# A change to a kernel

A Trainium2 kernel in raw Bass. Each change is traced through the code before it is run; then its result is given, and at the end why.

## The inputs

From the reference program:

~~~python
D_MODEL = 1024
BATCH = 1
SEQ = 256
DEPTH = 2
D_FF = 2816
GDN_HEADS = 8
GDN_DK = 128
GDN_DV = 128
GDN_CONV = 4
CHUNK = 64
CNV_CH = 1024
CNV_K = 31
W_Q = GDN_HEADS * GDN_DK
W_K = GDN_HEADS * GDN_DK
W_V = GDN_HEADS * GDN_DV
W_Z = GDN_HEADS * GDN_DV
W_BETA = GDN_HEADS
W_A = GDN_HEADS
W_GLU = 2 * CNV_CH
W_GATE = 2 * D_MODEL
SPLITS = [int(s) for s in np.cumsum([W_Q + W_K + W_V, W_Z, W_BETA, W_A, W_GLU])]
P_IN = W_Q + W_K + W_V + W_Z + W_BETA + W_A + W_GLU + W_GATE
RMS_EPS = 1e-6
LN_EPS = 1e-5
DEPTH_2 = 1
MLSTM_HEADS = 4
MLSTM_HEAD_DIM = 256
MLSTM_WIDTH = MLSTM_HEADS * MLSTM_HEAD_DIM
MLSTM_CHUNK = 128
N_GATE_COLS = 4 * MLSTM_HEADS
LRU_WIDTH = D_MODEL
LRU_BLOCKS = 8
LRU_BLOCK_DIM = LRU_WIDTH // LRU_BLOCKS
LRU_C = 8.0
CONV_WIDTH = 4
CONV_PAD = (2, 1)
PEER_HEADS = 8
PEER_N_KEYS = 128
PEER_N_EXPERTS = PEER_N_KEYS * PEER_N_KEYS
PEER_QUERY_DIM = 256
PEER_HALF = PEER_QUERY_DIM // 2
PEER_TOPK = 16
PEER_TOKEN_BLOCK = 128
EPS = 1e-6
def setup_inputs(seed=0):
    out = dict(first_inputs(seed))
    for name, value in second_inputs(seed + 1).items():
        if name != "x":
            out[name + "_2"] = value
    return out
def setup_inputs(seed=0):
    import zlib
    import numpy as np
    out = dict(_drawn_inputs(seed))
    spreads = {}
    factors = {'ffn1_norm_post': 2.688,
     'gdn_norm_w': 2.934,
     'ffn2_norm_pre': 3.137,
     'ffn2_norm_post': 4.137,
     'norm1_g_2': 3.819,
     'mlstm_conv_b_2': 5.119,
     'mlstm_norm_g_2': 50.59,
     'lru_b_r_2': 22.921,
     'lru_b_i_2': 8.0,
     'norm2_g_2': 22.379,
     'final_norm_g_2': 7.942}
    for name, (base, spread) in spreads.items():
        noise = np.random.default_rng([zlib.crc32(name.encode()), seed]).standard_normal(out[name].shape)
        drawn = base * np.exp(spread * noise) if base else spread * noise
        out[name] = __import__('jax').numpy.asarray(drawn.astype(out[name].dtype))
    for name, factor in factors.items():
        out[name] = (out[name] * factor).astype(out[name].dtype)
    return out
~~~

## The kernel

This version passes the check below. Parts that the changes do not touch are left out, as marked.

~~~python
from itertools import islice
import numpy as np
import concourse.bass as bass
from concourse import mybir
F32 = mybir.dt.float32
F32R = mybir.dt.float32r
I32 = mybir.dt.int32
U32 = mybir.dt.uint32
ALU = mybir.AluOpType
ACT = mybir.ActivationFunctionType
AX = mybir.AxisListType
P = 128
NT = 256
KT = 8
LAYERS = 2
D_FF = 2816
FF = D_FF // 256
RMS_EPS, LN_EPS = 1e-6, 1e-5
LOWEST = -3.0e38
SLOTS, BANKS, HIGHS, AHEAD = 6, 3, 4, 2
# ... lines 21 to 26 left out
    def by(self, ins, *key):
        self.n += self.unit
        assert self.value.get(key, None if self.counted else self.n) == self.n, key
        self.value[key] = self.n
        ins.then_inc(self.sem, self.unit)
    def at(self, *key):
        return self.sem, self.value[key] if self.counted else 0
# ... lines 34 to 36 left out
    def wait_ge(self, sem, value):
        if self.passed.get(sem.num, 0) < value:
            self.eng.wait_ge(sem, value)
            self.passed[sem.num] = value
# ... lines 41 to 52 left out
        self.high, self.low = s("weights_high"), s("weights_low")
        self.rest = s("weights_rest_by_pool")
        self.used = s("weights_used")
        self.x_high, self.x_low = s("operand_high"), s("operand_low")
# ... lines 57 to 60 left out
        self.turned, self.columns = s("turned"), s("param_columns")
        self.gain_in = [s(f"gain_row_in{i}", 16) for i in range(3)]
        self.y_half, self.squares_act, self.gained, self.mean = (
            s(n) for n in ("y_half_full", "squares_by_act", "squares_by_dve", "norm_mean"))
        self.std, self.inverse, self.diagonal, self.row, self.factor = (
            s(n) for n in ("norm_root", "norm_inverse", "norm_diagonal", "norm_row", "norm_factor_row"))
        self.x_turned, self.plain_act, self.plain_dve = s("residual_turned"), s("operand_by_act"), s("operand_by_dve")
        self.added_dve = s("residual_added")
# ... lines 69 to 85 left out
        self.dotted, self.gelu, self.weighed, self.diag, self.summed_v, self.taken = (
            s(n) for n in ("u_dotted", "expert_gelu", "expert_weighed", "diagonals", "expert_sum", "expert_sum_added"))
# ... lines 88 to 96 left out
        self.free = [[] for _ in range(8)]
    def bank_free(self, b):
        for sem, value in self.free[b]:
            self.pe.wait_ge(sem, value)
FFN_ORDER = [("gate", 0), ("up", 0), ("gate", 1), ("out", 0), ("up", 1)]
# ... lines 102 to 106 left out
        self.first, self.n = {}, 0
# ... lines 108 to 116 left out
        self.first[key] = self.n
        self.n += n
RING = Ring()
def columns(w, layer, col):
# ... lines 121 to 127 left out
def halves(t):
    return [t[:, :, q * P:(q + 1) * P] for q in range(2)]
class Pair:
    def __init__(self, hi, lo):
        self.hi, self.lo = hi, lo
class LayerParams:
# ... lines 134 to 136 left out
        self.cols = sb(f"param_cols{l}", [P, 97])
# ... lines 138 to 141 left out
    def gain(self, i):
        return self.cols[:, 8 * i:8 * i + 8]
class Memory:
    GLU_A, GLU_G, QKV, Z, GATES, TILES = 0, 8, 16, 40, 48, 64
# ... lines 146 to 149 left out
        self.bank = [nc.alloc_psum_tensor(f"bank{b}", [P, 512], F32) for b in range(2)]
# ... lines 151 to 157 left out
        at = lambda name, tiles, address: nc.alloc_sbuf_tensor_at(name, [P, tiles, NT], F32R, offset=address)
        tile = NT * 4
        self.low = [at(f"weights_low{s}", KT, self.ring_at + s * KT * tile) for s in range(SLOTS)]
        self.ones, self.ident, self.upto, self.from_ = (sb(n, [P, P]) for n in ("ones", "ident", "mask_s_le_t", "mask_s_ge_t"))
# ... lines 162 to 170 left out
        self.stat_ = sb("stat", [P, NT])
        self.eps = sb("rms_eps", [P, 16])
        self.sums, self.factors = sb("square_sums", [P, 8]), sb("norm_factors", [P, 4])
        self.stat = self.stat_[:, :]
        proj_at = self.next_address()
        self.proj = sb("proj", [P, self.TILES, NT])
        self.high = [at(f"weights_high{s}", KT, proj_at + (8 + s * KT) * tile) for s in range(HIGHS)]
# ... lines 178 to 185 left out
        self.x_tok, self.y_tok, self.spare_tok, self.operand_tok = (by_token(a) for a in (self.x, self.y, self.spare, self.operand))
        self.gain_row = [flat(self.proj[:, 48 + 4 * i:52 + 4 * i, :]) for i in range(3)]
        self.split_x = Pair(at("operand_hi", KT, operand_at), at("operand_lo", KT, operand_at + KT * tile))
# ... lines 189 to 194 left out
        self.rows = sb("param_rows", [P, 4, P])
# ... lines 196 to 208 left out
        self.bias = sb("gate_bias", [4, 4])
# ... lines 210 to 223 left out
class PeerMemory:
    def __init__(self, m):
        G = GROUP
        rows = flat(m.proj[:, :, :]).rearrange("p (s d) -> p s d", s=2 * G)
        first = RING.first["peer_q", 2]
# ... lines 229 to 232 left out
        self.gain = flat(m.operand[:, 4:8, :])
# ... lines 234 to 237 left out
        self.scratch, self.x_tok = m.spare_tok, m.x_tok
# ... lines 239 to 243 left out
        self.pairs = m.conv[:, 18, :]
        self.match = m.conv[:, 19, :].rearrange("p (a b) -> p a b", a=16)
        tables, at = flat(m.conv[:, 20:22, :]), [0]
# ... lines 247 to 259 left out
def sync_load(X, m, S, b, src, dst=None):
    s = b % SLOTS
    if b >= SLOTS:
        X.sp.wait_ge(*S.used.at(b - SLOTS))
    S.loaded[s].by(X.sync.dma_start(m.raw[s][:, :, :] if dst is None else dst, src), b)
def tensor_block(X, m, S, b, x, ready, bank):
    t, raw = X.tensor, m.raw[b % SLOTS]
    X.bank_free(bank)
    X.pe.wait_ge(*S.loaded[b % SLOTS].at(b))
    for q in range(2):
        out = m.bank[bank][:, q * NT:(q + 1) * NT]
        for k in range(KT):
            if q == 0 and k % 2 == 0 and ready:
                X.pe.wait_ge(*ready[k // 2])
            ins = t.matmul(out, raw[:, k, q * P:(q + 1) * P], x[:, k, :], start=(k == 0), stop=(k == KT - 1))
    S.used.by(ins, b)
def scalar_round(X, m, S, b, high, read_by=None):
    X.act.wait_ge(*S.loaded[b % SLOTS].at(b))
    if read_by is not None:
        X.act.wait_ge(*S.used.at(read_by))
    for q in range(2):
        S.high.by(X.scalar.copy(halves(high)[q], halves(m.raw[b % SLOTS])[q]), b, q)
def ffn_high(m, stage, i):
    return m.high[(i + (len(FFN_ORDER) if stage == ("ffn1", 1) else 0)) % HIGHS]
# ... lines 284 to 291 left out
MIX_BLOCKS = 32
def mix_high(m, l, i):
    return m.high[1 + (i + l) % 3]
# ... lines 295 to 298 left out
def pool_mix_rest(X, m, S, l, i):
    b = RING.first["glu", l] + i
    for q in range(2):
        X.pool.wait_ge(*S.high.at(b, q))
        S.rest.by(X.gpsimd.tensor_tensor(halves(m.low[b % SLOTS])[q], halves(m.raw[b % SLOTS])[q],
                                         halves(mix_high(m, l, i))[q].bitcast(F32), ALU.subtract), b, q)
def out_high(m, i):
    return [m.late_high[0], m.high[0], m.high[1], m.high[2], m.high[3], m.late_high[0], m.late_high[1], m.high[2]][i]
def scalar_out_round(X, m, S, l, i, halves_=(0, 1)):
    b = RING.first["gdn_o", l] + i
    high = out_high(m, i)
    X.act.wait_ge(*S.loaded[b % SLOTS].at(b))
    for q in halves_:
        S.high.by(X.scalar.copy(halves(high)[q], halves(m.raw[b % SLOTS])[q]), b, q)
def vector_out_rest(X, m, S, l, i, halves_=(0, 1)):
    b = RING.first["gdn_o", l] + i
    for q in halves_:
        X.dve.wait_ge(*S.high.at(b, q))
# ... lines 317 to 321 left out
def vector_split(X, m, S, stage, i):
    if i < len(FFN_ORDER):
        b = RING.first[stage] + i
        for q in range(2):
            X.dve.wait_ge(*S.high.at(b, q))
# ... lines 327 to 330 left out
def tensor_three(X, out, w_hi, w_lo, x_hi, x_lo, start, stop, skip=False):
# ... lines 332 to 335 left out
def tensor_split_block(X, m, S, b, high, low, x, ready=(), bank=None):
    bank = b % BANKS if bank is None else bank
    X.bank_free(bank)
    for q in range(2):
        X.pe.wait_ge(*low.at(b, q))
        hi, lo = halves(high)[q], halves(m.low[b % SLOTS])[q]
        for k in range(KT):
            if q == 0 and k % 2 == 0 and ready:
                X.pe.wait_ge(*ready[k // 2])
# ... lines 345 to 355 stand in the diff
    first = RING.first[stage]
    for b in range(first, first + n):
        tensor_block(X, m, S, b, x, ready if b == first else (), b % BANKS)
        X.free[b % BANKS] = [out.at(b)]
        yield
def scalar_take_block(X, m, S, b, dst):
    X.act.wait_ge(*S.used.at(b))
    S.out_act.by(X.scalar.copy(dst, m.two(b % BANKS)), b)
def scalar_blocks(X, m, S, stage, n, tile0):
    first = RING.first[stage]
# ... lines 366 to 369 left out
    for _ in steps:
# ... lines 371 to 387 left out
    S.const_pool.by(g.affine_select(out=m.pick[:, :, :], in_=m.pick[:, :, :], compare_op=ALU.is_equal, fill=0.0,
                                    base=0, pattern=[[-1, 16], [0, P]], channel_multiplier=1), "masks")
    g.iota(xor, pattern=[[1, P]], base=0, channel_multiplier=0)
    S.const_pool.by(g.iota(srow, pattern=[[0, P]], base=0, channel_multiplier=1), "iota")
def vector_constants(X, m, S):
    v, w = X.vector, X.dve
    xor, srow = m.conv[:, 0, 0:P].bitcast(I32), m.conv[:, 0, P:2 * P].bitcast(I32)
    tmp = m.conv[:, 1, 0:P].bitcast(I32)
    w.wait_ge(*S.const_pool.at("iota"))
    S.const_dve.by(v.tensor_tensor(xor, xor, srow, ALU.bitwise_xor), "xor")
    w.wait_ge(*S.const_dve.at("xor"))
    for l in range(7):
        S.const_dve.by(v.tensor_scalar(tmp, xor, l, None, ALU.logical_shift_right), "shift", l)
        w.wait_ge(*S.const_dve.at("shift", l))
        S.const_dve.by(v.tensor_scalar(m.level[:, l, :], tmp, 1.0, None, ALU.is_equal), "bit", l)
        w.wait_ge(*S.const_dve.at("bit", l))
        S.const_dve.by(v.tensor_tensor(m.level[:, l, :], m.level[:, l, :], m.upto[:, :], ALU.mult), "level", l)
    S.const_dve.by(v.tensor_scalar(m.beyond[:, :], m.upto[:, :], 1.0, 1e30, ALU.subtract, ALU.mult), "beyond")
    w.wait_ge(*S.const_dve.at("beyond"))
def sync_input(X, m, S, io):
    S.x_in.by(X.sync.dma_start(m.x_tok, io["x"][0].rearrange("(t p) c -> p t c", p=P)), 0)
GAIN_ROWS = {"post1": 0, "post": 1, "post2": 2}
def sync_gain_row(X, m, S, io, n):
    stage, l = n
# ... lines 412 to 431 left out
def sync_block_params(X, m, S, io):
    sp = X.sync
    rows = lambda a: a[0:1].rearrange("o (k c) -> (o k) c", c=P) if len(a.shape) == 2 else a[0:1].rearrange("o t (k c) -> (o t k) c", c=P)
    X.sp.wait_ge(*S.turned.at("params", LAYERS - 1))
# ... lines 436 to 439 left out
        at = 0
# ... lines 441 to 447 left out
    S.params.by(sp.dma_start(m.bias[:, 3:4], io["b_gates_2"][0:1, 12:16].rearrange("o h -> h o")), 2, "last")
def param_rows(m, l):
    if l < LAYERS:
        L = m.layer[l]
        return [(97, L.cols[:, :]), (96, L.gdn_w[:, :]), (128, L.dw_w[:, 0:128]), (120, L.dw_w[:, 128:248])]
    return [(104, m.block_w[:, 0:104]), (48, m.block_w[:, 104:152])]
def tensor_params(X, m, S, l):
    t = X.tensor
    X.pe.wait_ge(*S.params.at(l, "last"))
    every = param_rows(m, l)
    for i, (n, cols) in enumerate(every):
        X.bank_free(4 + i)
        ins = t.transpose(m.bank[4 + i][:, 0:n], m.rows[0:n, i, :], m.ident[0:n, 0:n])
        X.free[4 + i] = [S.columns.at(l)]
    S.turned.by(ins, "params", l)
def vector_params(X, m, S, l):
    v = X.vector
    X.dve.wait_ge(*S.turned.at("params", l))
    for i, (n, cols) in enumerate(param_rows(m, l)):
        ins = v.tensor_copy(cols, m.bank[4 + i][:, 0:n])
    S.columns.by(ins, l)
    if l < LAYERS:
        X.dve.wait_ge(*S.columns.at(l))
        for i in (1, 5):
            ins = v.tensor_scalar(m.layer[l].gain(i), m.layer[l].gain(i), 0.5, None, ALU.mult)
        S.columns.by(ins, l, "halved")
def columns_at(S, l):
    return S.columns.at(l, "halved") if l < LAYERS else S.columns.at(l)
def part(h, d):
    return h, slice(d * 512, d * 512 + 512)
def y_part(m, h, d):
# ... lines 479 to 536 stand in the diff
        X.pe.wait_ge(*S.diagonal.at(n, h))
        ins = X.tensor.matmul(m.bank[3][:, h * P:(h + 1) * P], m.ones[:, :], m.stat[:, h * P:(h + 1) * P], start=True, stop=True)
# ... lines 539 to 546 stand in the diff
def scalar_sqrt_table(X, m, n):
    X.scalar.activation(m.eps[:, n + 1:n + 2], m.eps[:, 0:1], ACT.Sqrt)
def tensor_keep_going(X, m, n, bank=2):
    X.bank_free(bank)
    for _ in range(n):
# ... lines 552 to 561 stand in the diff
        for q in range(2):
            k = 2 * i + q
            out, rows = m.bank[b][:, q * NT + h * P:q * NT + (h + 1) * P], m.x_tok[:, h, k * P:(k + 1) * P]
            if scaled:
                ins = X.tensor.matmul(out, rows, m.stat[:, h * P:(h + 1) * P], start=True, stop=True)
            else:
# ... lines 568 to 578 stand in the diff
            X.free[4 + 2 * h + d] = [S.gained.at(n, h, d), S.squares_act.at(n, h, d)]
def scalar_high(X, m, S, n, first, gain):
# ... lines 581 to 591 stand in the diff
        S.x_low.by(ins, n, i)
def split_taken(X, S, n, first):
    for i, b in enumerate(turn_banks(first)):
        X.free[b] = [S.plain_act.at(n, i) if n[0] == "mix" else S.x_low.at(n, i)]
def split_at(S, n):
    return [S.x_low.at(n, i) for i in range(4)]
def scalar_plain(X, m, S, n, first, gain, out, pairs, split=False):
    banks = turn_banks(first)
    for i in pairs:
        X.act.wait_ge(*S.x_turned.at(n, i))
        if split:
            X.act.wait_ge(*S.x_low.at(n, i))
# ... lines 604 to 606 left out
def vector_plain(X, m, S, n, first, gain, out, pairs):
    banks = turn_banks(first)
# ... lines 609 to 617 left out
        X.free[b] = [plain_at(S, n)[i]]
def vector_rest_of(X, S, n, i, split, src):
    X.dve.wait_ge(*S.x_high.at(n, i))
# ... lines 621 to 624 left out
        at = slice(h * P, (h + 1) * P)
# ... lines 626 to 632 left out
def sync_ffn(X, m, S, stage, l, w_in, w_out, blocks=range(len(FFN_ORDER))):
    for i in blocks:
        what, j = FFN_ORDER[i]
        b = RING.first[stage] + i
        if what == "out":
            sync_load(X, m, S, b, w_out[l:l + 1, j * 256:(j + 1) * 256, :].rearrange("o (k p) c -> p (o k) c", p=P),
                      wide(m.raw[b % SLOTS]))
        else:
            sync_load(X, m, S, b, columns(w_in, l, j * 256 + (D_FF if what == "up" else 0)))
def pre_norm_of(stage):
# ... lines 643 to 649 stand in the diff
        s = b % SLOTS
        if i == 1:
            tensor_factor_row(X, m, S, pre_norm_of(stage))
# ... lines 653 to 659 stand in the diff
            for bank in range(4, 8):
                X.bank_free(bank)
        w.wait_ge(*S.product_low.at(stage, j))
        w.wait_ge(*S.low.at(b, 1))
        hi, lo, x = wide(ffn_high(m, stage, i)), wide(m.low[s]), gated_of(m, j)
        tensor_token_block(X, m, S, b, hi, lo, lambda k: x.hi[:, k, :], lambda k: x.lo[:, k, :], j == 0, j == FF - 1, stage)
def scalar_ffn(X, m, S, stage):
    a, w, first = X.scalar, X.act, RING.first[stage]
# ... lines 668 to 675 stand in the diff
            w.wait_ge(*S.product.at(stage, j))
            if 0 < j < FF - 1:
                w.wait_ge(*S.used.at(first + FFN_ORDER.index(("out", j - 1))))
            S.product_high.by(a.copy(gated_of(m, j).hi[:, :, :], m.silu[:, :, :]), stage, j)
def vector_ffn(X, m, S, stage):
# ... lines 681 to 686 stand in the diff
        if what == "gate":
            if j == 0:
                vector_factor_row(X, m, S, pre_norm_of(stage))
            w.wait_ge(*S.used.at(first + i))
# ... lines 691 to 693 left out
        if what == "up":
# ... lines 695 to 697 left out
            w.wait_ge(*S.used.at(first + i))
            S.product.by(v.tensor_tensor(m.silu[:, :, :], m.silu[:, :, :], m.two((first + i) % BANKS), ALU.mult), stage, j)
            w.wait_ge(*S.product_high.at(stage, j))
            high, low = gated_of(m, j).hi[:, :, :], gated_of(m, j).lo[:, :, :]
# ... lines 702 to 706 left out
    step.by(v.scalar_tensor_tensor(out=a, in0=x, scalar=-1.0, in1=x, op0=ALU.mult, op1=ALU.max), n, "abs")
# ... lines 708 to 719 left out
        step.by(v.scalar_tensor_tensor(out=out, in0=out, scalar=2.0 / (2 * k + 1), in1=b, op0=ALU.add, op1=ALU.mult), n, k)
    w.wait_ge(*step.at(n, 1))
    step.by(v.scalar_tensor_tensor(out=out, in0=out, scalar=2.0, in1=a, op0=ALU.add, op1=ALU.mult), n, 0)
    w.wait_ge(*step.at(n, 0))
    step.by(v.scalar_tensor_tensor(out=out, in0=x, scalar=0.0, in1=out, op0=ALU.max, op1=ALU.add), n, "softplus")
def scalar_softplus(X, step, exp, n, a):
    X.act.wait_ge(*step.at(n, "abs"))
    exp.by(X.scalar.activation(a, a, ACT.Exp, scale=-1.0), n, "exp")
def vector_depthwise(X, S, n, src, dst, weight, taps, centre, tiles, bias=None, piece=None):
    v, w, done = X.vector, X.dve, 0
    order = [centre] + [k for k in range(taps) if k != centre]
    for at, k in enumerate(order):
# ... lines 732 to 745 left out
def tensor_head_sums(X, m, signal, key, squares, n_rows, bank, per_row=1):
    n = n_rows * per_row
    for i in range(n):
        ins = X.tensor.matmul(m.bank[bank][0:n_rows, 0:NT], m.onehot[:, i // per_row, 0:n_rows], squares(i),
                              start=(i == 0), stop=(i == n - 1))
    signal.by(ins, *key)
def vector_head_sums(X, m, signal, key, summed, out, bank, eps, scale=1.0):
    X.dve.wait_ge(*summed)
    signal.by(X.vector.tensor_scalar(out, m.bank[bank][0:out.shape[0], 0:NT], scale, eps, ALU.mult, ALU.add), *key, "mean")
    X.dve.wait_ge(*signal.at(*key, "mean"))
# ... lines 756 to 758 left out
def scalar_glu(X, m, S, l):
    a, L = X.scalar, m.layer[l]
    X.act.wait_ge(*S.out_act.at(RING.first["glu", l] + 7))
    for k in range(KT):
        S.glu_act.by(a.activation(m.proj[:, m.GLU_G + k, :], m.proj[:, m.GLU_G + k, :], ACT.Sigmoid,
                                  bias=L.cols[:, 88 + k:89 + k]), l, k)
# ... lines 765 to 768 left out
        S.glu_dve.by(v.scalar_tensor_tensor(out=proj[:, m.GLU_G + k, :], in0=proj[:, m.GLU_A + k, :], scalar=L.cols[:, 80 + k:81 + k],
                                            in1=proj[:, m.GLU_G + k, :], op0=ALU.add, op1=ALU.mult), l, k)
def vector_conformer_taps(X, m, S, l):
# ... lines 772 to 775 left out
    glu = lambda c: m.proj[:, m.GLU_G + c, :]
    acc = lambda c: m.bank[4 + c // 2][:, c % 2 * NT:(c % 2 + 1) * NT]
    for at, k in enumerate(range(last - 1, -1, -1)):
        s = last - k
        for c in range(KT):
            bias = L.cols[:, 48 + c:49 + c]
# ... lines 782 to 792 left out
        S.tap.by(v.scalar_tensor_tensor(out=m.proj[:, m.GLU_A + c, :], in0=glu(c), scalar=weight(last, c), in1=acc(c),
                                        op0=ALU.mult, op1=ALU.add), ("cnv", l), last, c)
        yield
FOURS = [slice(0, 4), slice(4, 8)]
def tensor_layernorm(X, m, S, l):
    t, w = X.tensor, X.pe
    for name, tile in (("mean", m.GLU_A), ("variance", m.GLU_G)):
        w.wait_ge(*(S.tap.at(("cnv", l), 30, KT - 1) if name == "mean" else S.ln_act.at(l, "squared", 1)))
# ... lines 801 to 804 left out
        X.free[3] = [S.ln_act.at(l, "mean") if name == "mean" else S.ln_dve.at(l, "variance")]
        yield
def scalar_layernorm(X, m, S, l):
    a, w, L = X.scalar, X.act, m.layer[l]
    glu, tmp = (m.proj[:, i:i + KT, :] for i in (m.GLU_A, m.GLU_G))
    w.wait_ge(*S.ln_pe.at(l, "mean"))
# ... lines 811 to 816 left out
    w.wait_ge(*S.ln_dve.at(l, "inverse"))
    S.ln_act.by(a.activation(m.stat, m.stat, ACT.Sqrt), l, "root")
    for i in range(4):
        w.wait_ge(*S.ln_dve.at(l, "scaled", i // 2))
# ... lines 821 to 824 left out
def vector_layernorm(X, m, S, l):
    v, w = X.vector, X.dve
    glu = m.proj[:, m.GLU_A:m.GLU_A + KT, :]
    spread = m.stat.unsqueeze(1).to_broadcast([P, 4, NT])
    w.wait_ge(*S.ln_act.at(l, "mean"))
# ... lines 830 to 838 left out
        S.ln_dve.by(v.tensor_tensor(glu[:, f, :], glu[:, f, :], spread, ALU.mult), l, "scaled", i)
# ... lines 840 to 845 left out
        ins = X.scalar.mul(m.conv[:, c, :], m.two(b % BANKS)[:, q, :], m.layer[l].gdn_w[:, 72 + c:73 + c])
# ... lines 847 to 869 left out
        ins = g.tensor_copy(m.w_heads[:, :, 32 * i:32 * i + n], src[:, :, n * i:n * i + n])
# ... lines 871 to 877 left out
        ins = t.matmul(m.bank[4][0:40, 0:NT], m.w_heads[:, k, 0:40], m.y[:, k, :], start=(k == 0), stop=(k == KT - 1))
# ... lines 879 to 1027 left out
def vector_diff(X, m, S, l, g):
    v, tok, D = X.vector, m.tok, m.delta[g]["D"]
    X.dve.wait_ge(*S.delta_pe.at(l, "G_rows", g))
    for i in range(4):
        h = 4 * g + i
        G = m.bank[4 + i // 2][:, (i % 2) * NT:(i % 2 + 1) * NT]
# ... lines 1034 to 1192 left out
def vector_delta(X, m, S, l):
# ... lines 1194 to 1234 left out
    w.wait_ge(*V.at(l, "o_norms", "mean"))
# ... lines 1236 to 1245 left out
def scalar_delta(X, m, S, l):
# ... lines 1247 to 1279 left out
    w.wait_ge(*V.at(l, "o_norms", "inverse"))
# ... lines 1281 to 1294 left out
def sync_mixer(X, m, S, io, l):
    for name, w, col, n in (("glu", "mix_w_in", 4112, 8), ("qkv", "mix_w_in", 0, 12), ("z", "mix_w_in", 3072, 4),
                            ("gates", "mix_w_in", 6160, 8), ("cnv_o", "cnv_w_o", 0, 4), ("gdn_o", "gdn_w_o", 0, 4)):
        for i in range(n):
            sync_load(X, m, S, RING.first[name, l] + i, columns(io[w], l, col + i * 256))
    sync_rows(X, m, S, RING.first["mix_o", l], io["mix_w_out"], l)
# ... lines 1301 to 1307 stand in the diff
    finish(blocks("qkv", 12, lambda i: S.tap.at(("gdn", l), 2, 2 * i + 1)))
    for i, _ in enumerate(blocks("z", 4, copied("z"))):
        if i == 1:
# ... lines 1311 to 1334 left out
    for i in range(4):
        b, x = RING.first["mix_o", l] + i, m.split_merged
        X.pe.wait_ge(*S.low.at(b, 1))
        X.pe.wait_ge(*S.x_low.at(("merged", l), i))
# ... lines 1339 to 1382 left out
def vector_mixer(X, m, S, l):
# ... lines 1384 to 1400 left out
    for b in range(4):
        block = RING.first["cnv_o", l] + b
        w.wait_ge(*S.used.at(block))
# ... lines 1404 to 1411 left out
    for b in range(4):
        block = RING.first["gdn_o", l] + b
        w.wait_ge(*S.used.at(block))
# ... lines 1415 to 1426 left out
def tensor_mlstm_gates(X, m, S):
    t, w = X.tensor, X.pe
    ready = plain_at(S, "norm1")
    w.wait_ge(*S.heads_pool.at(2))
    X.bank_free(4)
    for k in range(KT):
        w.wait_ge(*ready[k // 2])
# ... lines 1434 to 1512 left out
def scalar_lru(X, m, S):
# ... lines 1514 to 1517 left out
    for d in range(2):
        for pair in range(4):
# ... lines 1520 to 1522 left out
            for i, (dst, bias) in enumerate(((R, 104), (I, 120))):
                b = 3 + 2 * i + pair % 2
                w.wait_ge(*S.lru_pe.at(d, pair, i))
                for q in range(2):
                    n = 2 * pair + q
                    ins = a.activation(dst[:, n, :], m.bank[b][:, q * NT:(q + 1) * NT], ACT.Sigmoid,
                                       bias=m.block_w[:, bias + 8 * d + n:bias + 8 * d + n + 1])
# ... lines 1530 to 1838 left out
def vector_block_two(X, m, S):
# ... lines 1840 to 1850 left out
    finish(vector_depthwise(X, S, "mlc", lambda c: proj[:, m.XM + c, :], lambda c: m.conv[:, c, :],
                            lambda k, c: m.block_w[:, 8 + 8 * k + c:9 + 8 * k + c], 4, 2, range(KT),
                            bias=lambda c: m.block_w[:, 40 + c:41 + c]))
# ... lines 1854 to 1863 left out
    for h in range(2):
        w.wait_ge(*(S.used.at(first["w_out", 2] + 3) if h else S.y_half.at("w_out")))
        for d in range(2):
            _, at = part(h, d)
            S.added_dve.by(v.tensor_tensor(m.x_tok[:, h, at], m.x_tok[:, h, at], y_part(m, h, d), ALU.add), "w_out", h, d)
def block_added_at(S):
    return lambda h, d: S.added_dve.at("w_out", h, d)
# ... lines 1871 to 1959 left out
def vector_choose(X, m, S, K, n):
    v, w, p = X.vector, X.dve, n % 3
    half, h = HEAD_TURNS[n]
    taken = [0]
# ... lines 1964 to 1973 left out
    rows = lambda a: a.unsqueeze(2).to_broadcast([P, 16, 16])
    cols = lambda a: a.unsqueeze(1).to_broadcast([P, 16, 16])
# ... lines 1976 to 2042 left out
def vector_add_row(X, m, S, K, i, s):
    v, w, r, sum_ = X.vector, X.dve, i * GROUP + s, dve_sum(m, K, i)
    row, weight, rows = K.v[r % len(K.v)][0], K.weights[i % 2][:, s:s + 1], dve_rows(i)
# ... lines 2046 to 2054 left out
    w.wait_ge(*(S.added_v.at(i - 1, dve_rows(i - 1)[-1]) if s == rows[0] else S.added_v.at(i, rows[rows.index(s) - 1])))
# ... lines 2056 to 2160 left out
def scalar_last_norm(X, m, S, K, t):
    a, w = X.scalar, X.act
    w.wait_ge(*S.taken.at(t))
    S.last_act.by(a.activation(K.scratch[:, t, :], K.x_tok[:, t, :], ACT.Square, accum_out=K.ss[:, 2 * t:2 * t + 1]), t, "squares")
    r = K.ss[:, 2 * t + 1:2 * t + 2]
    w.wait_ge(*S.last_dve.at(t, "inverse"))
    S.last_act.by(a.activation(r, r, ACT.Sqrt), t, "root")
def vector_last_norm(X, m, S, K, t):
    v, w = X.vector, X.dve
    w.wait_ge(*S.x_in.at("gain"))
# ... lines 2171 to 2173 left out
    w.wait_ge(*S.last_dve.at(t, "mean"))
# ... lines 2175 to 2177 left out
def sync_store(X, m, S, K, io):
    for t in range(2):
        X.sp.wait_ge(*S.last_dve.at(t, "out"))
        S.stored.by(X.sync.dma_start(io["out"][0, t * P:(t + 1) * P, :], K.x_tok[:, t, :]), t)
# ... lines 2182 to 2189 stand in the diff
        sync_mixer(X, m, S, io, l)
        if l + 1 < LAYERS:
            sync_layer_params(X, m, S, io, l + 1)
# ... lines 2193 to 2198 left out
        sync_ffn(X, m, S, ("ffn2", l), l, io["ffn2_w_in"], io["ffn2_w_out"], range(AHEAD, len(FFN_ORDER)))
    sync_block(X, m, S, io)
    sync_scores(X, m, S, K, io)
# ... lines 2202 to 2227 stand in the diff
def scalar_program(X, m, S, K):
    X.act.wait_ge(*S.const_pool.at("eps"))
    scalar_sqrt_table(X, m, 0)
# ... lines 2231 to 2247 stand in the diff
        scalar_first_splits(X, m, S, ("ffn2", l))
# ... lines 2249 to 2277 stand in the diff
    for l in range(LAYERS):
        g = m.layer[l].gain
        X.dve.wait_ge(*columns_at(S, l))
# ... lines 2281 to 2290 stand in the diff
            vector_split(X, m, S, ("ffn2", l), i)
        vector_post_norm(X, m, S, ("post", l), mix_out_at(S, l), 1.0)
        vector_low(X, m, S, ("pre2", l), first["ffn2", l], g(4))
        vector_ffn(X, m, S, ("ffn2", l))
        vector_post_norm(X, m, S, ("post2", l), ffn_y_at(S, ("ffn2", l)), 4.0)
    X.dve.wait_ge(*columns_at(S, LAYERS))
    vector_normed_operand(X, m, S, "norm1", first["xl", 2], m.block_w[:, 0:8])
    vector_block_two(X, m, S)
    vector_normed_operand(X, m, S, "norm2", first["peer_q", 2], m.block_w[:, 96:104])
    vector_counting(X, m, S, K)
    vector_experts(X, m, S, K)
    vector_last_norm(X, m, S, K, 1)
def pool_program(X, m, S, K, io):
    pool_constants(X, m, S)
    for l in range(LAYERS):
        pool_head_weights(X, m, S, l)
        for i in range(AHEAD):
            pool_mix_rest(X, m, S, l, i)
        for i in range(AHEAD, MIX_BLOCKS):
            pool_mix_rest(X, m, S, l, i)
        if l + 1 == LAYERS:
            pool_head_weights(X, m, S, LAYERS)
    pool_lru_branch(X, m, S)
    pool_counting(X, m, S, K)
    pool_experts(X, m, S, K, io)
# ... lines 2316 to 2340 left out
~~~

## The check

Each version is built for the chip and then run in the instruction-level simulator with its race detector on. The run must end, and the outputs must be finite and agree with the reference within bounds. A version can fail by a data race, a semaphore race, a deadlock, NaN or inf, wrong values, a read of memory that it has not written, or a refusal by the build. The simulator fills memory that was never written with NaN and refuses most reads of bytes that still belong to an earlier tile.

## Change 1, to the kernel above

~~~diff
--- before.py
+++ after.py
@@ -345,11 +345,33 @@
             ins = tensor_three(X, m.bank[bank][:, q * NT:(q + 1) * NT], hi[:, k, :], lo[:, k, :], x.hi[:, k, :], x.lo[:, k, :],
                                k == 0, k == KT - 1)
     S.used.by(ins, b)
-def tensor_mix_blocks(X, m, S, l, name, n, taken, ready=()):
+def tensor_entry_block(X, m, S, b, high, low, n):
+    bank, x = b % BANKS, m.split_x
+    X.bank_free(bank)
+    out = lambda q: m.bank[bank][:, q * NT:(q + 1) * NT]
+    for q in range(2):
+        X.pe.wait_ge(*low.at(b, q))
+    for k in range(KT):
+        X.pe.wait_ge(*S.x_high.at(n, k))
+        for q in range(2):
+            hi, lo = halves(high)[q], halves(m.low[b % SLOTS])[q]
+            X.tensor.matmul(out(q), hi[:, k, :], x.hi[:, k, :], start=k == 0, stop=False, skip_group_check=True)
+            X.tensor.matmul(out(q), lo[:, k, :], x.hi[:, k, :], start=False, stop=False, skip_group_check=True)
+    for k in range(KT):
+        if k % 2 == 0:
+            X.pe.wait_ge(*S.x_low.at(n, k // 2))
+        for q in range(2):
+            ins = X.tensor.matmul(out(q), halves(high)[q][:, k, :], x.lo[:, k, :], start=False, stop=k == KT - 1, skip_group_check=True)
+    S.used.by(ins, b)
+def tensor_mix_blocks(X, m, S, l, name, n, taken, entry=None):
     first = RING.first[name, l]
     for i in range(n):
         b = first + i
-        tensor_split_block(X, m, S, b, mix_high(m, l, b - RING.first["glu", l]), S.rest, m.split_x, ready if i == 0 else ())
+        high = mix_high(m, l, b - RING.first["glu", l])
+        if entry and i == 0:
+            tensor_entry_block(X, m, S, b, high, S.rest, entry)
+        else:
+            tensor_split_block(X, m, S, b, high, S.rest, m.split_x)
         X.free[b % BANKS] = [taken(i)]
         yield
 def tensor_blocks(X, m, S, stage, n, x, out, ready=()):
@@ -479,58 +501,77 @@
     return m.bank[4 + 2 * h + d][:, :]
 def mean_of(c):
     return c / (KT * P)
+def scalar_branch_square(X, m, S, n, h, d):
+    _, at = part(h, d)
+    S.squares_act.by(X.scalar.activation(m.operand_tok[:, h, at], y_part(m, h, d), ACT.Square, accum_out=m.sums[:, 2 * h + d:2 * h + d + 1]), n, h, d)
 def scalar_post_norm(X, m, S, n, ready, c):
     for h in range(2):
         X.act.wait_ge(*ready[h])
-        for d in (1, 0):
-            if d == 0:
-                X.act.wait_ge(*S.gained.at(n, h, 0))
-            _, at = part(h, d)
-            S.squares_act.by(X.scalar.activation(m.operand_tok[:, h, at], y_part(m, h, d), ACT.Square, accum_out=m.sums[:, 2 * h + d:2 * h + d + 1]), n, h, d)
+        scalar_branch_square(X, m, S, n, h, 1)
+        X.act.wait_ge(*S.gained.at(n, h, 0))
+        scalar_branch_square(X, m, S, n, h, 0)
         X.act.wait_ge(*S.mean.at(n, h))
         X.act.wait_ge(*S.squares_act.at(n, h, 0))
         S.std.by(X.scalar.activation(m.factors[:, h:h + 1], m.sums[:, 2 * h:2 * h + 1], ACT.Sqrt, bias=m.sums[:, 2 * h + 1:2 * h + 2],
                                      scale=mean_of(c)), n, h)
+def vector_gain_branch(X, m, S, n, ready, c, h):
+    v, w, gain, other = X.vector, X.dve, m.gain_row[GAIN_ROWS[n[0]]], m.sums[:, 2 * h + 1:2 * h + 2]
+    w.wait_ge(*ready[h])
+    for d in range(2):
+        _, at = part(h, d)
+        if d:
+            w.wait_ge(*S.squares_act.at(n, h, 1))
+            S.mean.by(v.tensor_scalar(other, other, mean_of(c), c * RMS_EPS, ALU.mult, ALU.add), n, h)
+        S.gained.by(v.tensor_tensor(m.spare_tok[:, h, at], y_part(m, h, d), gain[:, at], ALU.mult), n, h, d)
+def vector_add_branch(X, m, S, n, h, d):
+    _, at = part(h, d)
+    if d == 0:
+        X.dve.wait_ge(*S.std.at(n, h))
+        S.inverse.by(X.vector.reciprocal(m.factors[:, h:h + 1], m.factors[:, h:h + 1]), n, h)
+        X.dve.wait_ge(*S.inverse.at(n, h))
+    S.added_dve.by(X.vector.scalar_tensor_tensor(out=m.x_tok[:, h, at], in0=m.spare_tok[:, h, at], scalar=m.factors[:, h:h + 1],
+                                                 in1=m.x_tok[:, h, at], op0=ALU.mult, op1=ALU.add), n, h, d)
 def vector_post_norm(X, m, S, n, ready, c):
-    v, w, gain = X.vector, X.dve, m.gain_row[GAIN_ROWS[n[0]]]
-    w.wait_ge(*S.gain_in[GAIN_ROWS[n[0]]].at(n))
-    for h in range(2):
-        other = m.sums[:, 2 * h + 1:2 * h + 2]
-        w.wait_ge(*ready[h])
-        for d in range(2):
-            _, at = part(h, d)
-            if d:
-                w.wait_ge(*S.squares_act.at(n, h, 1))
-                S.mean.by(v.tensor_scalar(other, other, mean_of(c), c * RMS_EPS, ALU.mult, ALU.add), n, h)
-            S.gained.by(v.tensor_tensor(m.spare_tok[:, h, at], y_part(m, h, d), gain[:, at], ALU.mult), n, h, d)
-        w.wait_ge(*S.std.at(n, h))
-        S.inverse.by(v.reciprocal(m.factors[:, h:h + 1], m.factors[:, h:h + 1]), n, h)
-        w.wait_ge(*S.inverse.at(n, h))
-        for d in range(2):
-            _, at = part(h, d)
-            S.added_dve.by(v.scalar_tensor_tensor(out=m.x_tok[:, h, at], in0=m.spare_tok[:, h, at], scalar=m.factors[:, h:h + 1],
-                                                  in1=m.x_tok[:, h, at], op0=ALU.mult, op1=ALU.add), n, h, d)
+    X.dve.wait_ge(*S.gain_in[GAIN_ROWS[n[0]]].at(n))
+    vector_gain_branch(X, m, S, n, ready, c, 0)
+    vector_add_branch(X, m, S, n, 0, 0)
+    vector_gain_branch(X, m, S, n, ready, c, 1)
+    vector_add_branch(X, m, S, n, 0, 1)
+    vector_add_branch(X, m, S, n, 1, 0)
+    vector_add_branch(X, m, S, n, 1, 1)
 def added_at(S, n):
     return lambda h, d: S.added_dve.at(n, h, d)
-def scalar_token_squares(X, m, S, n, ready, scratch):
+def scalar_token_squares(X, m, S, n, h, ready, scratch):
+    for d in range(2):
+        _, at = part(h, d)
+        X.act.wait_ge(*ready(h, d))
+        S.squares_act.by(X.scalar.activation(scratch[:, h, at], m.x_tok[:, h, at], ACT.Square,
+                                             accum_out=m.sums[:, 4 + 2 * h + d:5 + 2 * h + d]), n, h, d)
+def vector_token_mean(X, m, S, n, h):
+    other = m.sums[:, 4 + 2 * h:5 + 2 * h]
+    X.dve.wait_ge(*S.squares_act.at(n, h, 0))
+    S.mean.by(X.vector.tensor_scalar(other, other, mean_of(1.0), RMS_EPS, ALU.mult, ALU.add), n, h)
+def scalar_token_root(X, m, S, n, h):
+    X.act.wait_ge(*S.mean.at(n, h))
+    X.act.wait_ge(*S.squares_act.at(n, h, 1))
+    S.std.by(X.scalar.activation(m.factors[:, 2 + h:3 + h], m.sums[:, 5 + 2 * h:6 + 2 * h], ACT.Sqrt, bias=m.sums[:, 4 + 2 * h:5 + 2 * h],
+                                 scale=mean_of(1.0)), n, h)
+def scalar_token_norm(X, m, S, n, ready, scratch):
+    scalar_token_squares(X, m, S, n, 0, ready, scratch)
+    scalar_token_squares(X, m, S, n, 1, ready, scratch)
+    scalar_token_root(X, m, S, n, 0)
+    scalar_token_root(X, m, S, n, 1)
+def vector_diagonal(X, m, S, n, h):
+    factor = m.factors[:, 2 + h:3 + h]
+    X.dve.wait_ge(*S.std.at(n, h))
+    S.inverse.by(X.vector.reciprocal(factor, factor), n, h)
+    X.dve.wait_ge(*S.inverse.at(n, h))
+    S.diagonal.by(X.vector.tensor_scalar(m.stat[:, h * P:(h + 1) * P], m.ident[:, :], factor, None, ALU.mult), n, h)
+def vector_token_norm(X, m, S, n):
     for h in range(2):
-        for d in range(2):
-            _, at = part(h, d)
-            X.act.wait_ge(*ready(h, d))
-            S.squares_act.by(X.scalar.activation(scratch[:, h, at], m.x_tok[:, h, at], ACT.Square,
-                                                 accum_out=m.sums[:, 4 + 2 * d + h:5 + 2 * d + h]), n, h, d)
-def vector_squares_sum(X, m, S, n):
-    X.dve.wait_ge(*S.squares_act.at(n, 1, 1))
-    S.mean.by(X.vector.tensor_tensor(m.sums[:, 4:6], m.sums[:, 4:6], m.sums[:, 6:8], ALU.add), n)
-def scalar_token_root(X, m, S, n):
-    X.act.wait_ge(*S.mean.at(n))
-    S.std.by(X.scalar.activation(m.factors[:, 2:4], m.sums[:, 4:6], ACT.Sqrt, bias=m.eps[:, 0:1], scale=mean_of(1.0)), n)
-def vector_diagonals(X, m, S, n):
-    X.dve.wait_ge(*S.std.at(n))
-    S.inverse.by(X.vector.reciprocal(m.factors[:, 2:4], m.factors[:, 2:4]), n)
-    X.dve.wait_ge(*S.inverse.at(n))
+        vector_token_mean(X, m, S, n, h)
     for h in range(2):
-        S.diagonal.by(X.vector.tensor_scalar(m.stat[:, h * P:(h + 1) * P], m.ident[:, :], m.factors[:, 2 + h:3 + h], None, ALU.mult), n, h)
+        vector_diagonal(X, m, S, n, h)
 def tensor_factor_row(X, m, S, n):
     X.bank_free(3)
     for h in range(2):
@@ -539,8 +580,6 @@
     S.row.by(ins, n)
     X.free[3] = [S.factor.at(n)]
 def vector_factor_row(X, m, S, n):
-    vector_squares_sum(X, m, S, n)
-    vector_diagonals(X, m, S, n)
     X.dve.wait_ge(*S.row.at(n))
     S.factor.by(X.vector.tensor_copy(m.stat, m.bank[3][:, 0:NT]), n)
     X.dve.wait_ge(*S.factor.at(n))
@@ -552,10 +591,12 @@
         X.tensor.matmul(m.bank[bank][:, 0:P], m.ones[:, :], m.ones[:, :], start=True, stop=True)
 def turn_banks(first):
     return [3, 4, 5, (first + 2) % BANKS]
-def tensor_turn(X, m, S, n, h, first, ready, scaled):
+def tensor_turn(X, m, S, n, first, ready, scaled, h, pairs):
+    banks = turn_banks(first)
     if scaled:
         X.pe.wait_ge(*S.diagonal.at(n, h))
-    for i, b in enumerate(turn_banks(first)):
+    for i in pairs:
+        b = banks[i]
         if h == 0:
             X.bank_free(b)
         X.pe.wait_ge(*ready(h, i // 2))
@@ -568,11 +609,16 @@
                 ins = X.tensor.transpose(out, rows, m.ident[:, :])
         if h == 1:
             S.x_turned.by(ins, n, i)
-def tensor_boundary(X, m, S, n, first, ready, scaled, before, between):
+def tensor_boundary(X, m, S, n, first, ready, scaled, before):
     tensor_keep_going(X, m, before, first % BANKS)
-    tensor_turn(X, m, S, n, 0, first, ready, scaled)
-    tensor_keep_going(X, m, between, first % BANKS)
-    tensor_turn(X, m, S, n, 1, first, ready, scaled)
+    if scaled:
+        for pairs in ((0, 1), (2, 3)):
+            for h in range(2):
+                tensor_turn(X, m, S, n, first, ready, scaled, h, pairs)
+    else:
+        tensor_turn(X, m, S, n, first, ready, scaled, 0, range(4))
+        tensor_keep_going(X, m, before // 2, first % BANKS)
+        tensor_turn(X, m, S, n, first, ready, scaled, 1, range(4))
 def y_taken(X, S, n):
     for h in range(2):
         for d in range(2):
@@ -581,11 +627,10 @@
     for i, b in enumerate(turn_banks(first)):
         X.act.wait_ge(*S.x_turned.at(n, i))
         for q, k in enumerate((2 * i, 2 * i + 1)):
-            ins = X.scalar.activation(m.split_x.hi[:, k, :], m.bank[b][:, q * NT:(q + 1) * NT], ACT.Copy, scale=gain[:, k:k + 1])
-        S.x_high.by(ins, n, i)
+            S.x_high.by(X.scalar.activation(m.split_x.hi[:, k, :], m.bank[b][:, q * NT:(q + 1) * NT], ACT.Copy, scale=gain[:, k:k + 1]), n, k)
 def vector_low(X, m, S, n, first, gain):
     for i, b in enumerate(turn_banks(first)):
-        X.dve.wait_ge(*S.x_high.at(n, i))
+        X.dve.wait_ge(*S.x_high.at(n, 2 * i + 1))
         for q, k in enumerate((2 * i, 2 * i + 1)):
             ins = X.vector.scalar_tensor_tensor(out=m.split_x.lo[:, k, :], in0=m.bank[b][:, q * NT:(q + 1) * NT], scalar=gain[:, k:k + 1],
                                                 in1=m.split_x.hi[:, k, :].bitcast(F32), op0=ALU.mult, op1=ALU.subtract)
@@ -643,7 +688,7 @@
     return ("pre1" if stage[0] == "ffn1" else "pre2", stage[1])
 def gated_of(m, j):
     return m.split_gated[1 if j == FF - 1 else 0]
-def tensor_ffn(X, m, S, stage, ready):
+def tensor_ffn(X, m, S, stage):
     w, first = X.pe, RING.first[stage]
     for i, (what, j) in enumerate(FFN_ORDER):
         b = first + i
@@ -653,7 +698,10 @@
             if stage[0] == "ffn2":
                 tensor_params(X, m, S, stage[1] + 1)
         if what != "out":
-            tensor_split_block(X, m, S, b, ffn_high(m, stage, i), S.low, m.split_x, ready if i == 0 else ())
+            if i:
+                tensor_split_block(X, m, S, b, ffn_high(m, stage, i), S.low, m.split_x)
+            else:
+                tensor_entry_block(X, m, S, b, ffn_high(m, stage, i), S.low, pre_norm_of(stage))
             X.free[b % BANKS] = [S.gate_scaled.at(stage, j) if what == "gate" else S.product.at(stage, j)]
             continue
         if j == 0:
@@ -668,8 +716,6 @@
     for i, (what, j) in enumerate(FFN_ORDER):
         scalar_split(X, m, S, stage, i + AHEAD)
         if what == "gate":
-            if j == 0:
-                scalar_token_root(X, m, S, pre_norm_of(stage))
             w.wait_ge(*S.gate_scaled.at(stage, j))
             S.silu.by(a.activation(m.silu[:, :, :], m.silu[:, :, :], ACT.Silu), stage, j)
         elif what == "up":
@@ -681,6 +727,8 @@
     v, w, first = X.vector, X.dve, RING.first[stage]
     by_token = m.stat.unsqueeze(1).to_broadcast([P, 2, NT])
     for i, (what, j) in enumerate(FFN_ORDER):
+        if i == 0:
+            vector_token_norm(X, m, S, pre_norm_of(stage))
         vector_split(X, m, S, stage, i + AHEAD)
         if i == 2 and stage[0] == "ffn2":
             vector_params(X, m, S, stage[1] + 1)
@@ -1301,7 +1349,7 @@
 def tensor_mixer(X, m, S, l):
     blocks = lambda name, n, taken, ready=(): tensor_mix_blocks(X, m, S, l, name, n, taken, ready)
     copied = lambda name: lambda i: S.out_act.at(RING.first[name, l] + i)
-    for i, _ in enumerate(blocks("glu", 8, copied("glu"), split_at(S, ("mix", l)))):
+    for i, _ in enumerate(blocks("glu", 8, copied("glu"), ("mix", l))):
         if i == 0:
             tensor_head_scalars(X, m, S, l)
     tensor_scalars_by_token(X, m, S, l)
@@ -2182,8 +2230,9 @@
     X.sp.wait_ge(*S.stored.at(1))
 def sync_program(X, m, S, K, io):
     sync_input(X, m, S, io)
-    sync_ffn(X, m, S, ("ffn1", 0), 0, io["ffn1_w_in"], io["ffn1_w_out"], range(AHEAD))
+    sync_ffn(X, m, S, ("ffn1", 0), 0, io["ffn1_w_in"], io["ffn1_w_out"], range(1))
     sync_layer_params(X, m, S, io, 0)
+    sync_ffn(X, m, S, ("ffn1", 0), 0, io["ffn1_w_in"], io["ffn1_w_out"], range(1, AHEAD))
     sync_gain_row(X, m, S, io, ("post1", 0))
     for l in range(LAYERS):
         sync_ffn(X, m, S, ("ffn1", l), l, io["ffn1_w_in"], io["ffn1_w_out"], range(0 if l else AHEAD, len(FFN_ORDER)))
@@ -2202,26 +2251,28 @@
     sync_store(X, m, S, K, io)
 def x_ready_at(S, l):
     return added_at(S, ("post2", l - 1)) if l else lambda h, d: S.x_in.at(0)
-def tensor_to_split(X, m, S, n, stage, ready, scaled, before, between):
-    tensor_boundary(X, m, S, n, RING.first[stage], ready, scaled, before, between)
+def tensor_to_split(X, m, S, n, stage, ready, scaled, before):
+    tensor_boundary(X, m, S, n, RING.first[stage], ready, scaled, before)
     split_taken(X, S, n, RING.first[stage])
 def tensor_program(X, m, S, K):
     X.pe.wait_ge(*S.const_pool.at("masks"))
-    tensor_params(X, m, S, 0)
     for l in range(LAYERS):
-        tensor_to_split(X, m, S, ("pre1", l), ("ffn1", l), x_ready_at(S, l), False, 8, 8 if l else 0)
-        tensor_ffn(X, m, S, ("ffn1", l), split_at(S, ("pre1", l)))
+        tensor_to_split(X, m, S, ("pre1", l), ("ffn1", l), x_ready_at(S, l), False, 10 if l else 0)
+        if not l:
+            tensor_params(X, m, S, 0)
+            tensor_keep_going(X, m, 12)
+        tensor_ffn(X, m, S, ("ffn1", l))
         y_taken(X, S, ("post1", l))
-        tensor_to_split(X, m, S, ("mix", l), ("glu", l), added_at(S, ("post1", l)), True, 12, 8)
+        tensor_to_split(X, m, S, ("mix", l), ("glu", l), added_at(S, ("post1", l)), True, 20)
         tensor_mixer(X, m, S, l)
         y_taken(X, S, ("post", l))
-        tensor_to_split(X, m, S, ("pre2", l), ("ffn2", l), added_at(S, ("post", l)), False, 8, 8)
-        tensor_ffn(X, m, S, ("ffn2", l), split_at(S, ("pre2", l)))
+        tensor_to_split(X, m, S, ("pre2", l), ("ffn2", l), added_at(S, ("post", l)), False, 10)
+        tensor_ffn(X, m, S, ("ffn2", l))
         y_taken(X, S, ("post2", l))
-    tensor_boundary(X, m, S, "norm1", RING.first["xl", 2], added_at(S, ("post2", LAYERS - 1)), True, 12, 8)
+    tensor_boundary(X, m, S, "norm1", RING.first["xl", 2], added_at(S, ("post2", LAYERS - 1)), True, 20)
     plain_taken(X, S, "norm1", RING.first["xl", 2])
     tensor_block_two(X, m, S)
-    tensor_boundary(X, m, S, "norm2", RING.first["peer_q", 2], block_added_at(S), True, 8, 4)
+    tensor_boundary(X, m, S, "norm2", RING.first["peer_q", 2], block_added_at(S), True, 12)
     plain_taken(X, S, "norm2", RING.first["peer_q", 2])
     tensor_scores(X, m, S, K)
     tensor_experts(X, m, S, K)
@@ -2231,17 +2282,18 @@
     for l in range(LAYERS):
         g, first = m.layer[l].gain, RING.first
         if not l:
+            scalar_token_norm(X, m, S, ("pre1", 0), x_ready_at(S, 0), m.y_tok)
             scalar_split(X, m, S, ("ffn1", 0), 0)
         X.act.wait_ge(*columns_at(S, l))
         scalar_high(X, m, S, ("pre1", l), first["ffn1", l], g(0))
-        if not l:
+        if l:
+            scalar_token_norm(X, m, S, ("pre1", l), x_ready_at(S, l), m.y_tok)
+        else:
             scalar_split(X, m, S, ("ffn1", 0), 1)
-        scalar_token_squares(X, m, S, ("pre1", l), x_ready_at(S, l), m.y_tok)
         scalar_ffn(X, m, S, ("ffn1", l))
         scalar_sqrt_table(X, m, 1 + 3 * l)
         scalar_post_norm(X, m, S, ("post1", l), ffn_y_at(S, ("ffn1", l)), 4.0)
-        scalar_token_squares(X, m, S, ("mix", l), added_at(S, ("post1", l)), m.y_tok)
-        scalar_token_root(X, m, S, ("mix", l))
+        scalar_token_norm(X, m, S, ("mix", l), added_at(S, ("post1", l)), m.y_tok)
         scalar_high(X, m, S, ("mix", l), first["glu", l], g(2))
         scalar_plain(X, m, S, ("mix", l), first["glu", l], g(2), m.y, range(4), split=True)
         scalar_mixer(X, m, S, l)
@@ -2249,29 +2301,25 @@
         scalar_sqrt_table(X, m, 3 + 3 * l)
         scalar_post_norm(X, m, S, ("post", l), mix_out_at(S, l), 1.0)
         scalar_high(X, m, S, ("pre2", l), first["ffn2", l], g(4))
-        scalar_token_squares(X, m, S, ("pre2", l), added_at(S, ("post", l)), m.y_tok)
+        scalar_token_norm(X, m, S, ("pre2", l), added_at(S, ("post", l)), m.y_tok)
         scalar_ffn(X, m, S, ("ffn2", l))
         scalar_sqrt_table(X, m, 2 + 3 * l)
         scalar_post_norm(X, m, S, ("post2", l), ffn_y_at(S, ("ffn2", l)), 4.0)
     X.act.wait_ge(*columns_at(S, LAYERS))
-    scalar_token_squares(X, m, S, "norm1", added_at(S, ("post2", LAYERS - 1)), m.y_tok)
-    scalar_token_root(X, m, S, "norm1")
+    scalar_token_norm(X, m, S, "norm1", added_at(S, ("post2", LAYERS - 1)), m.y_tok)
     scalar_plain(X, m, S, "norm1", first["xl", 2], m.block_w[:, 0:8], m.operand, (0, 2))
     scalar_block_two(X, m, S)
     scalar_sub_keys(X, m, S, K)
     scalar_sqrt_table(X, m, 7)
-    scalar_token_squares(X, m, S, "norm2", block_added_at(S), m.operand_tok)
-    scalar_token_root(X, m, S, "norm2")
+    scalar_token_norm(X, m, S, "norm2", block_added_at(S), m.operand_tok)
     scalar_plain(X, m, S, "norm2", first["peer_q", 2], m.block_w[:, 96:104], m.operand, (0, 2))
     scalar_scores(X, m, S, K)
     scalar_experts(X, m, S, K)
     scalar_last_norm(X, m, S, K, 1)
 def vector_normed_operand(X, m, S, n, first, gain):
-    vector_squares_sum(X, m, S, n)
-    vector_diagonals(X, m, S, n)
+    vector_token_norm(X, m, S, n)
     vector_plain(X, m, S, n, first, gain, m.operand, (1, 3))
 def vector_program(X, m, S, K):
-    vector_constants(X, m, S)
     vector_split(X, m, S, ("ffn1", 0), 0)
     vector_params(X, m, S, 0)
     first = RING.first
@@ -2281,10 +2329,10 @@
         vector_low(X, m, S, ("pre1", l), first["ffn1", l], g(0))
         if not l:
             vector_split(X, m, S, ("ffn1", l), 1)
+            vector_constants(X, m, S)
         vector_ffn(X, m, S, ("ffn1", l))
         vector_post_norm(X, m, S, ("post1", l), ffn_y_at(S, ("ffn1", l)), 4.0)
-        vector_squares_sum(X, m, S, ("mix", l))
-        vector_diagonals(X, m, S, ("mix", l))
+        vector_token_norm(X, m, S, ("mix", l))
         vector_low(X, m, S, ("mix", l), first["glu", l], g(2))
         vector_mixer(X, m, S, l)
         for i in range(AHEAD):
~~~

### Trace

**Step 1. The diff, hunk by hunk.**
- `tensor_entry_block` is new: first block of a stage, bank `b % 3`, waits on `S.x_high.at(n, k)` for 8 values of k, then `S.x_low` for 4.
- `tensor_mix_blocks`: `ready` becomes `entry`.
- Post-norm: split into branch helpers. `m.sums[:, 0:4]`, `m.factors[:, 0:2]`; the `S.mean`, `S.std`, `S.inverse` keys stay.
- Token norm: sums columns become `4+2h+d`, and mean, root and diagonal go per half. `scalar_token_norm` and `vector_token_norm` are new.
- `vector_factor_row` drops the sum and the diagonals.
- `tensor_turn`/`tensor_boundary`: take pairs of banks, in a new order when scaled.
- `scalar_high` signals per k; `vector_low` waits on `2*i+1`.
- `tensor_ffn`, `scalar_ffn`, `vector_ffn`: entry block, root removed from ACT, `vector_token_norm` at i == 0.
- `tensor_mixer`: passes `("mix", l)`.
- `sync_program`: parameter load goes between blocks 0 and 1.
- `tensor_program`: `tensor_params(0)` goes after the first boundary.
- `scalar_program`: token norm of `("pre1", 0)` goes first.
- `vector_program`: constants go later.

**Step 2. Entry block, accumulation bits.** For k = 0 the order is q = 0 `start=True`, q = 0 lo, q = 1 `start=True`, q = 1 lo. Both halves lie in one 2 KiB bank (columns 0–255 and 256–511). Does the second `start` damage the first half? The Trainium skill's PSUM page says a `first_mm` clears the written-bits of the whole bank in the quadrants written, while the data stays. After q = 1's start the bits of columns 0–255 are clear, so at k = 1 the q = 0 hi matmul, with `start=False`, overwrites columns 0–255. The hi and lo products of k = 0 for half q = 0 are lost. Nothing closes this: no later term restores k = 0. It is a value fault in every entry block, unless execution never gets that far. In the old block each q ran all its k before the next start, so it did no such harm.

**Step 3. Post-norm, middle of the run.** ACT does square (h,1), waits `gained (h,0)`, does square (h,0), then waits mean and roots. DVE does gain (0,0), mean 0, gain (0,1), then `vector_add_branch(0,0)` waits `std (0)`. ACT reaches that root without needing anything of half 1. For half 1 the DVE needs `ready[1]` and `squares_act (1,1)`, both free of later DVE work. `factors` column h is reciprocated before both adds. No cycle here.

**Step 4. Token-norm columns.** Squares write columns 4, 5 for h = 0 and 6, 7 for h = 1. The mean rewrites column `4+2h` after `squares_act (h,0)`; the root reads `5+2h` after `squares_act (h,1)` and uses `4+2h` as bias after `mean (h)`. This gives ss1/1024 + ss0/1024 + eps, the right mean. `factors[:, 2+h]` is then inverted after `std`. Operands are `[P, 1]` in SBUF, legal for both engines.

**Step 5. ACT at l = 0.** The order is `scalar_sqrt_table`, then `scalar_token_norm(("pre1", 0))`, then `scalar_split(("ffn1", 0), 0)`, then `columns_at`, then `scalar_high`. The norm contains `scalar_token_root(…, 0)`, which begins `X.act.wait_ge(*S.mean.at(n, h))`. Who increments that? `vector_token_mean`, called by `vector_token_norm`, and for `("pre1", 0)` the only call is in `vector_ffn` at i = 0. `S.mean` holds 0 before it, since the printed post-norm increments come later on DVE; the awaited value is 1.

**Step 6. DVE up to that point.** Its first work is now `vector_split(X, m, S, ("ffn1", 0), 0)`, which runs `X.dve.wait_ge(*S.high.at(b, q))` for block 0. The increment of `S.high` for an FFN block is ACT's rounding in `scalar_split`, whose body is left out, but the call stands behind the norm in ACT's stream. Could the left-out body be irrelevant? A second link needs none of it: `vector_low` waits `S.x_high.at(n, 1)`, which the printed `scalar_high` makes, also behind ACT's wait for the mean. `vector_low` precedes `vector_ffn`. So ACT waits for DVE's mean, and DVE waits for ACT's `x_high`. The cycle closes on printed lines alone. In the old version ACT only did the squares there, with the root inside `scalar_ffn`, so the wait for the mean came after `scalar_high`.

**Step 7. PE at l = 0.** `tensor_to_split` ends in `split_taken`, which sets `X.free[4] = [S.x_low.at(("pre1", 0), 1)]`. `tensor_params(0)` then calls `bank_free(4)` for i = 0, so PE waits for `x_low` of pair 1. That comes from `vector_low`, while DVE is in `vector_params(0)` before it, waiting `S.turned.at("params", 0)`, the signal of the last transpose in `tensor_params`. Does another path make `x_low`? Banks for first = `RING.first["ffn1", 0]` are `[3, 4, 5, (first+2) % 3]`, so bank 4 is pair 1 whatever first is, and `n[0]` is `"pre1"`, not `"mix"`. This is a second, independent cycle, PE against DVE. Formerly `tensor_params(0)` ran before the turn, with bank 4's list still empty.

**Step 8. Layer 1 and other stages.** At l = 1 ACT does `scalar_high` before the norm, and DVE does `vector_low` before `vector_token_norm`; no cycle. For `("mix", l)` the norm comes first on both engines, and PE's turn waits `diagonal`, made by DVE without `x_high`. That is consistent.

**Step 9. `sync_program` and constants.** Block 0, layer parameters, then block 1: no slot is reused and no wait precedes them beyond what the parameter load has in left-out lines. `vector_constants` moved later writes `m.level` and `m.beyond`, whose printed uses are none before the mixer. It reads the iota in `m.conv`, which no printed line overwrites in between. This hunk adds no fault that shows.

**Step 10. Weighing.** Three faults stand. The overwritten k = 0 terms of step 2 would give finite wrong values, but need a first entry block to run. That block waits `S.x_high`, which never arrives. The two cycles of steps 6 and 7 lie before it, do not depend on timing, and hold on every schedule. The forecast is a hang at the very start: ACT in the wait for the mean, DVE in the wait for ACT's rounding, PE soon stuck behind them.

Verdict before the run: it deadlocks (chance of passing: 2 in 100).

### Result

The version deadlocked.

~~~text
DeadlockException: Deadlock detected!
simulate(): machine quiescent with 60 timeline(s) still parked — deadlock:
  core 0 I-13656: parked on SemWait { wait: SyncWait { sync_type: semaphore, id: 128, ant_name: Some("norm_mean"), wait_mode: sem_ge_imm, wait_value: Some(1), wait_reg: None }, receive_overhead_ns: 4 }
  core 0 I-16116: parked on SemWait { wait: SyncWait { sync_type: semaphore, id: 106, ant_name: Some("weights_high"), wait_mode: sem_ge_imm, wait_value: Some(1), wait_reg: None }, receive_overhead_ns: 7 }
  core 0 I-21599: parked on SemWait { wait: SyncWait { sync_type: semaphore, id: 106, ant_name: Some("weights_high"), wait_mode: sem_ge_imm, wait_value: Some(67), wait_reg: None }, receive_overhead_ns: 35 }
[cut]
~~~

## Trying a fix

Steps 5 and 6 found it: norm_mean 1 is ACT's parked root, weights_high 1 DVE's first split; the message is cut after weights_high 67. Roots must follow scalar_high; step 7 needs parameter banks outside turn_banks; step 2 needs one start per bank. These keep the new order.

~~~diff
--- before.py
+++ after.py
@@ -356,5 +356,5 @@
         for q in range(2):
             hi, lo = halves(high)[q], halves(m.low[b % SLOTS])[q]
-            X.tensor.matmul(out(q), hi[:, k, :], x.hi[:, k, :], start=k == 0, stop=False, skip_group_check=True)
+            X.tensor.matmul(out(q), hi[:, k, :], x.hi[:, k, :], start=k == 0 and q == 0, stop=False, skip_group_check=True)
             X.tensor.matmul(out(q), lo[:, k, :], x.hi[:, k, :], start=False, stop=False, skip_group_check=True)
     for k in range(KT):
@@ -479,7 +479,10 @@
     every = param_rows(m, l)
     for i, (n, cols) in enumerate(every):
-        X.bank_free(4 + i)
-        ins = t.transpose(m.bank[4 + i][:, 0:n], m.rows[0:n, i, :], m.ident[0:n, 0:n])
-        X.free[4 + i] = [S.columns.at(l)]
+        b, at = 6 + i // 2, i % 2 * P
+        if i % 2 == 0:
+            X.bank_free(b)
+        ins = t.transpose(m.bank[b][:, at:at + n], m.rows[0:n, i, :], m.ident[0:n, 0:n])
+        if i % 2 == 1:
+            X.free[b] = [S.columns.at(l)]
     S.turned.by(ins, "params", l)
 def vector_params(X, m, S, l):
@@ -487,5 +490,6 @@
     X.dve.wait_ge(*S.turned.at("params", l))
     for i, (n, cols) in enumerate(param_rows(m, l)):
-        ins = v.tensor_copy(cols, m.bank[4 + i][:, 0:n])
+        at = i % 2 * P
+        ins = v.tensor_copy(cols, m.bank[6 + i // 2][:, at:at + n])
     S.columns.by(ins, l)
     if l < LAYERS:
@@ -2283,5 +2287,6 @@
         g, first = m.layer[l].gain, RING.first
         if not l:
-            scalar_token_norm(X, m, S, ("pre1", 0), x_ready_at(S, 0), m.y_tok)
+            for h in range(2):
+                scalar_token_squares(X, m, S, ("pre1", 0), h, x_ready_at(S, 0), m.y_tok)
             scalar_split(X, m, S, ("ffn1", 0), 0)
         X.act.wait_ge(*columns_at(S, l))
@@ -2291,4 +2296,6 @@
         else:
             scalar_split(X, m, S, ("ffn1", 0), 1)
+            for h in range(2):
+                scalar_token_root(X, m, S, ("pre1", 0), h)
         scalar_ffn(X, m, S, ("ffn1", l))
         scalar_sqrt_table(X, m, 1 + 3 * l)
~~~

ACT now rounds both weight blocks and makes x_high before it waits for the mean, which DVE makes after vector_low. The parameter transposes use banks 6 and 7, so PE waits for no x_low there. The first start clears the bank's bits, so the other half's first product overwrites. The new risk is two transposes per parameter bank, and left-out lines that expect banks 4 and 5; a pass is likely. Chance of passing: 77 in 100.

The patched version passed the check.

The pass confirms that the three repairs, made in five hunks, are together enough; no run tested one alone, and the patched version was not run on a chip. The patch cures both cycles and the second start. It gives up the roots ahead of ACT's first split, so at the head of ACT's stream "These keep the new order" holds only for the squares. "Roots must follow scalar_high" is one choice: DVE's means could move forward instead. Banks outside `turn_banks` are also one choice for step 7: `tensor_params(0)` could go back before the turn. `tensor_keep_going(X, m, 12)` still takes bank 2 by default, but it stands behind the parameter transposes, so DVE can pass `vector_params` whatever PE waits for there.

## Why change 1 failed

The deciding rule is this: each engine runs its own stream in order, so a wait blocks every increment queued behind it. It comes from the separate instruction streams, joined by semaphores alone. Before the change the root stood in `scalar_ffn`, and `tensor_params` ran while bank 4's list was empty.

For the entry block the rule is one `start` per bank while two groups are open; running each half to its end protected it before.

A chip would hang too: the Trainium skill's page on debugging hangs names unsatisfiable semaphore waits as a cause (not run).

The trace in hindsight. Steps 5 and 6 decided the first stop. Step 7's PE cycle is not shown by the cut message; the patched version removes it with banks 6 and 7, and the pass fits that without testing it alone. Step 2's lost k = 0 terms never ran in the failing version; the patched version starts only at `k == 0 and q == 0`, and no run shows the entry block with the old start. Step 6 first leaned on the left-out body of `scalar_split`, then closed the cycle through the printed `scalar_high`. Its remark that the old ACT stream did the squares "there" is false: they stood after `scalar_high` and the second split, not at the head. Step 9 rests partly on left-out lines about `m.conv` and the parameter load; the patched version kept both moves and passed, which bears it out for this check.

To carry over. When a helper that waits for another engine is moved earlier in a stream, list what that other engine waits for before it signals, and check that none of it is queued behind the moved wait; do the same for bank releases when a PE block moves past a boundary. When two accumulation groups on disjoint columns of one bank and the same quadrants are interleaved, give only the first matmul a start, or zero the region first and give none.
